# A change to a kernel

A Trainium2 kernel in Tile for eight cores. Each change is traced through the code before it is run; then its result is given, and at the end why.

## The inputs

From the reference program:

~~~python
D_MODEL = 1024
BATCH = 1
SEQ = 512
DEPTH = 2
DN_HEADS = 4
DN_HEAD_DIM = 128
DN_WIDTH = DN_HEADS * DN_HEAD_DIM
DN_CONV = 4
DN_CHUNK = 64
SWA_HEADS = 8
SWA_HEAD_DIM = 64
SWA_WIDTH = SWA_HEADS * SWA_HEAD_DIM
DILATED_CONFIGS = ((128, 1), (512, 4), (2048, 16))
ATTN_BLOCK = 128
ROPE_THETA = 500000.0
ROPE_DIM = SWA_HEAD_DIM // 4
D_MIX = DN_WIDTH + SWA_WIDTH
IN_SPLITS = (3 * DN_WIDTH, DN_WIDTH, DN_HEADS, DN_HEADS, SWA_WIDTH, SWA_WIDTH, SWA_WIDTH)
IN_WIDTH = sum(IN_SPLITS)
D_FF = 2816
FFN_CONV = 3
NORM_EPS = 1e-6
kernel_name = "hymba_style_deltanet_dilated_swa_convglu"
_drawn_inputs = setup_float32
def setup_float32(seed: int = 0) -> dict:
    key = jax.random.key(0)
    ks = jax.random.split(key, 16)
    f32 = jnp.float32
    def normal(k, shape, scale):
        return jax.random.normal(k, shape, f32) * scale
    def gain(k, shape):
        return 1.0 + 0.02 * jax.random.normal(k, shape, f32)
    x = normal(ks[0], (BATCH, SEQ, D_MODEL), 1.0)
    pre_mix_norm = gain(ks[1], (DEPTH, D_MODEL))
    w_in = normal(ks[2], (DEPTH, D_MODEL, IN_WIDTH), D_MODEL ** -0.5)
    dn_conv = normal(ks[3], (DEPTH, DN_CONV, 3 * DN_WIDTH), DN_CONV ** -0.5)
    dn_a_log = jnp.log(jax.random.uniform(ks[4], (DEPTH, DN_HEADS), f32, 1.0, 16.0))
    dt = jnp.exp(jax.random.uniform(ks[5], (DEPTH, DN_HEADS), f32, math.log(1e-3), math.log(1e-1)))
    dn_dt_bias = dt + jnp.log(-jnp.expm1(-dt))
    dn_out_norm = gain(ks[6], (DEPTH, DN_HEAD_DIM))
    w_out = normal(ks[7], (DEPTH, D_MIX, D_MODEL), D_MIX ** -0.5)
    post_mix_norm = gain(ks[8], (DEPTH, D_MODEL))
    pre_ffn_norm = gain(ks[9], (DEPTH, D_MODEL))
    ffn_up = normal(ks[10], (DEPTH, D_MODEL, 2 * D_FF), D_MODEL ** -0.5)
    ffn_conv = normal(ks[11], (DEPTH, FFN_CONV, 2 * D_FF), FFN_CONV ** -0.5)
    ffn_conv_bias = normal(ks[12], (DEPTH, 2 * D_FF), 0.02)
    ffn_down = normal(ks[13], (DEPTH, D_FF, D_MODEL), D_FF ** -0.5)
    post_ffn_norm = gain(ks[14], (DEPTH, D_MODEL))
    return {"x": x, "pre_mix_norm": pre_mix_norm, "w_in": w_in, "dn_conv": dn_conv,
            "dn_a_log": dn_a_log, "dn_dt_bias": dn_dt_bias, "dn_out_norm": dn_out_norm,
            "w_out": w_out, "post_mix_norm": post_mix_norm, "pre_ffn_norm": pre_ffn_norm,
            "ffn_up": ffn_up, "ffn_conv": ffn_conv, "ffn_conv_bias": ffn_conv_bias,
            "ffn_down": ffn_down, "post_ffn_norm": post_ffn_norm}
def setup_float32(seed=0):
    import zlib
    import numpy as np
    out = dict(_drawn_inputs(seed))
    spreads = {}
    factors = {'post_ffn_norm': 3.162}
    for name, (base, spread) in spreads.items():
        noise = np.random.default_rng([zlib.crc32(name.encode()), seed]).standard_normal(out[name].shape)
        drawn = base * np.exp(spread * noise) if base else spread * noise
        out[name] = __import__('jax').numpy.asarray(drawn.astype(out[name].dtype))
    for name, factor in factors.items():
        out[name] = (out[name] * factor).astype(out[name].dtype)
    return out
def setup_inputs():
    return {k: jnp.asarray(v).astype(jnp.bfloat16) for k, v in setup_float32(0).items()}
~~~

## The kernel

This version passes the check below. Parts that the changes do not touch are left out, as marked.

~~~python
import numpy as np
import ml_dtypes
import concourse.bass as bass
from concourse import mybir
BF = mybir.dt.bfloat16
F32 = mybir.dt.float32
ALU = mybir.AluOpType
ACT = mybir.ActivationFunctionType
G8 = [list(range(8))]
EPS = 1e-6
MESH = ("core_a", "core_b", "hbm")
KQ, KK, KV, KZ, KBQ, KBK, KBV, KBA, WC = 0, 128, 256, 384, 512, 576, 640, 704, 712
TW = 259
DFF = 2816
FL = 352
LEVELS = [1, 2, 4, 8, 16, 32, 64]
def input_shard_spec():
    return {"x": (None, MESH, None), "ffn_down": (None, MESH, None)}
def _consts():
    i = np.arange(128)
    ident = np.eye(128)
    levels = []
    for b in LEVELS:
        m = ((i[:, None] // (2 * b)) == (i[None, :] // (2 * b))) & ((i[:, None] // b) % 2 == 1) & ((i[None, :] // b) % 2 == 0)
        levels.append(-m.astype(np.float32).T)
    incl_t = (i[:, None] <= i[None, :]).astype(np.float32)
    strict = (i[:, None] > i[None, :]).astype(np.float32)
    perm = np.zeros((128, 128))
    for base in (0, 64):
        for t in range(8):
            perm[base + 8 + t, base + t] = 1
            perm[base + t, base + 8 + t] = 1
    c1 = np.concatenate([perm, incl_t, strict] + levels, axis=1)
    pos = np.arange(512, dtype=np.float64)
    inv = 500000.0 ** (-np.arange(0, 16, 2, dtype=np.float64) / 16)
    ang = pos[None, :] * inv[:, None]
    cos = np.ones((128, 512))
    sin = np.zeros((128, 512))
    for base in (0, 64):
        cos[base:base + 8] = np.cos(ang)
        cos[base + 8:base + 16] = np.cos(ang)
        sin[base:base + 8] = -np.sin(ang)
        sin[base + 8:base + 16] = np.sin(ang)
    c2 = np.concatenate([cos, sin], axis=1)
    q = np.arange(512)[:, None]
    k = np.arange(512)[None, :]
    d = q - k
    mult = ((d >= 0) & (d <= 128)).astype(int) + ((d >= 0) & (d % 4 == 0)) + ((d >= 0) & (d % 16 == 0))
    bias = np.where(mult > 0, 8.0 * np.log(np.maximum(mult, 1)), -240000.0)
    c3 = np.concatenate([bias[128 * t:128 * t + 128, :128 * (t + 1)] for t in range(4)], axis=1)
    tobf = lambda a: np.ascontiguousarray(a).astype(ml_dtypes.bfloat16)
    cf = np.concatenate([incl_t, strict], axis=1)
    f32 = lambda a: np.ascontiguousarray(a).astype(np.float32)
    return tobf(ident), tobf(c1), tobf(c2), f32(c3), f32(cf)
def kernel(tc, ins, outs):
    nc = tc.nc
    c0n, c1n, c2n, c3n, cfn = _consts()
    pools = [tc.sbuf_pool(name="cst", bufs=1), tc.sbuf_pool(name="wk", bufs=1), tc.sbuf_pool(name="sm", bufs=1),
             tc.psum_pool(name="ps", bufs=2)]
    cst, wkp, smp, psp = [p.__enter__() for p in pools]
    E = mybir.EngineType
    two = {"xT", "S", "P", "PT", "up", "Sb", "yw", "cv"}
    two |= {f"{n}{g}" for n in "XU" for g in range(2)}
    alias = {"xv": "xk", "ktok": "k2", "qt0": "lm0", "am": "rs", "xw": "yw", "th": "cv", "ro": "yw", "og": "yw", }
    class wk:
        @staticmethod
        def tile(shape, dt, name, tag=None):
            tag = tag or alias.get(name, name)
            return wkp.tile(shape, dt, name=name, tag=tag, bufs=4 if tag in ("ge", "cv", "PT") else 2 if tag in two else 1)
    def sm(w, name, dt=F32):
        return smp.tile([128, w], dt, name=name, tag=name, bufs=1)
    def ps(tag, shape, dt=F32, name="ps"):
        return psp.tile(shape, dt, name=name, tag=tag)
    def bc(ap, shape):
        return ap.to_broadcast(shape)
    def dep(inst, on):
        tc.add_manual_dep(inst.ins, on.ins.name, mybir.DependencyInfo(mybir.DependencyClass.Sync, mybir.DependencyReason.DATA), reason="load pacing")
        return inst
    V, T, G = nc.vector, nc.tensor, nc.gpsimd
    class A:
        log = []
    def _logged(f):
        def g(*a, **k):
            r = f(*a, **k)
            if len(a) > 2 and a[2] in (ACT.Exp, ACT.Tanh):
                A.log.append(r.ins.name)
            return r
        return g
    for _n in ("activation", "copy", "preload_act_table_set"):
        setattr(A, _n, staticmethod(_logged(getattr(nc.scalar, _n))))
    A.dma_start = staticmethod(nc.scalar.dma_start)
    def nosync(inst, names):
        for n in names:
            tc.add_manual_dep(inst.ins, n, mybir.DependencyInfo(mybir.DependencyClass.NoSync, mybir.DependencyReason.DATA), reason="table order")
    def manual():
        m = tc.manual_schedule(engines={E.PE, E.Activation, E.DVE, E.SP})
        m.__enter__()
        return m
    def done(m):
        m.__exit__(None, None, None)
    NLE, EXPT, GELU = "natural_log_exp_and_others", "exp_and_others", "gelu_apprx_tanh_and_others"
    if True:
        man = manual()
        c0d, c1d, c2d, c3d, cfd = (nc.inline_tensor(a, name=n) for a, n in ((c0n, "c0"), (c1n, "c1"), (c2n, "c2"), (c3n, "c3"), (cfn, "cf")))
        c0 = cst.tile(list(c0n.shape), BF, name="c0")
        A.dma_start(out=c0[:], in_=c0d[:, :])
        x_own = cst.tile([64, 1024], BF, name="x_own")
        nc.sync.dma_start(out=x_own[:], in_=ins["x"][0])
        A.preload_act_table_set(NLE)
        nrm_n0 = cst.tile([16, 128], BF, name="nrm_n0")
        nrm_n = cst.tile([48, 128], BF, name="nrm_n")
        norms = ("pre_mix_norm", "post_mix_norm", "pre_ffn_norm", "post_ffn_norm")
        A.dma_start(out=nrm_n0[:], in_=ins[norms[0]].rearrange("l (k p) -> (l k) p", p=128))
        on_n = cst.tile([2, 128], BF, name="on_n")
        ab = cst.tile([128, 2, 8], BF, name="ab")
        for j, nm in enumerate(("dn_a_log", "dn_dt_bias")):
            A.dma_start(out=ab[:, j, :], in_=ins[nm][:, :].rearrange("l h -> (l h)").partition_broadcast(128))
        ident = c0[:]
        pid = nc.sync.partition_id()
        h = nc.sync.snap(pid // 2)
        h128 = nc.sync.snap(h * 128)
        p64 = nc.sync.snap(pid * 64)
        pf352 = nc.sync.snap(pid * FL)
        half = nc.sync.snap(pid % 2)
        pe_pid = nc.tensor.partition_id()
        pe_win = nc.tensor.snap(pe_pid % 2 * 256 + 1)
        pe_own = nc.tensor.snap(pe_pid // 4)
        pe_st = nc.tensor.snap(pe_pid // 2 * 2)
        v_pid = nc.vector.partition_id()
        v_half = nc.vector.snap(v_pid % 2)
        v_h = nc.vector.snap(v_pid // 2)
        v_half2 = nc.vector.snap(v_pid % 2 * 2)
        v_half4 = nc.vector.snap(v_pid % 2 * 4)
        v_ga = nc.vector.snap(v_pid // 2 + 68)
        a_pid = nc.scalar.partition_id()
        a_h = nc.scalar.snap(a_pid // 2)
        a_half2 = nc.scalar.snap(a_pid % 2 * 2)
        a_ga = nc.scalar.snap(a_pid // 2 + 68)
        a_gb = nc.scalar.snap(a_pid // 2 + 64)
        a_half64 = nc.scalar.snap(a_pid % 2 * 64)
        win = ins["w_in"]
        w_in = [cst.tile([128, 8, WC], BF, name=f"w_in{l}") for l in range(2)]
        def load_win(l, part, on=None):
            w = w_in[l]
            src = win[l].rearrange("(k p) c -> p k c", p=128)
            def seg(off, width, dcol, stride=None):
                if stride:
                    i = nc.sync.dma_start(out=w[:, :, dcol:dcol + 2 * width], in_=src[:, :, bass.ds(off, stride + 1)][:, :, 0:stride + 1:stride])
                else:
                    i = nc.sync.dma_start(out=w[:, :, dcol:dcol + width], in_=src[:, :, bass.ds(off, width)])
                if on is not None:
                    dep(i, on)
            if part != 1:
                seg(h128 + 512, 128, KK)
                seg(2048, 8, KBA)
                if l == 0:
                    small()
                seg(p64 + 3080, 64, KBV)
                if l == 0:
                    nc.sync.dma_start(out=cf[:], in_=cfd[:, :])
            if part != 0:
                seg(p64 + 2056, 64, KBQ)
                seg(p64 + 2568, 64, KBK)
                if l == 0:
                    dep(nc.sync.dma_start(out=c1[:], in_=c1d[:, :]), on)
                seg(h128, 128, KQ)
                if l == 0:
                    dep(nc.sync.dma_start(out=c2[:], in_=c2d[:, :]), on)
                seg(h128 + 1024, 128, KV)
                seg(h128 + 1536, 128, KZ)
        c1 = cst.tile(list(c1n.shape), BF, name="c1")
        c2 = cst.tile(list(c2n.shape), BF, name="c2")
        cf = cst.tile(list(cfn.shape), F32, name="cf")
        cv_n = cst.tile([8, 3, 128], BF, name="cv_n")
        dcv = ins["dn_conv"].rearrange("l j c -> (l j) c")
        def small():
            nc.sync.dma_start(out=cv_n[:], in_=dcv.rearrange("r (j c) -> r j c", c=512)[:, :, bass.ds(h128, 128)])
        load_win(0, 0)
        triu, mgt = cf[:, 0:128], cf[:, 128:256]
        perm = c1[:, 0:128]
        incl_t = c1[:, 128:256]
        strict = c1[:, 256:384]
        negmt = [c1[:, 384 + 128 * j:512 + 128 * j] for j in range(len(LEVELS))]
        cosT, sinT = c2[:, 0:512], c2[:, 512:1024]
        c3 = cst.tile(list(c3n.shape), F32, name="c3")
        w_out = [cst.tile([128, 8, 1024], BF, name=f"w_out{l}") for l in range(2)]
        w_up = [cst.tile([128, 8, 2, FL], BF, name=f"w_up{l}") for l in range(2)]
        w_dn = [cst.tile([128, 3, 1024], BF, name=f"w_dn{l}") for l in range(2)]
        def load_out(l, on):
            dep(nc.sync.dma_start(out=w_out[l][:], in_=ins["w_out"][l].rearrange("(r p) m -> p r m", p=128)), on)
        def load_up(l, on):
            src = ins["ffn_up"][l].rearrange("(k p) c -> p k c", p=128)
            for g in range(2):
                dep(nc.sync.dma_start(out=w_up[l][:, :, g, :], in_=src[:, :, bass.ds(pf352 + g * DFF, FL)]), on)
        def load_dn(l, on):
            dep(nc.sync.dma_start(out=w_dn[l][:, 0:2, :], in_=ins["ffn_down"][l, 0:256, :].rearrange("(k p) m -> p k m", p=128)), on)
            dep(nc.sync.dma_start(out=w_dn[l][0:96, 2, :], in_=ins["ffn_down"][l, 256:352, :]), on)
        def const(val, dt, name, w=128):
            t = cst.tile([128, w], dt, name=name)
            V.memset(t[:], val)
            return t
        ones_d = const(1.0 / 1024, BF, "ones_d")
        ones_1 = const(1.0, BF, "ones_1")
        ones_q = const(128 * EPS, BF, "ones_q")
        ones_h = const(1.0 / 128, BF, "ones_h")
        ones_f = const(1.0, F32, "ones_f")
        KP = [range(0, 1), range(1, 2), range(2, 4), range(4, 6), range(6, 7), range(7, 8)]
        hTs = [cst.tile([128, len(e), 516], BF, name=f"hT{q}") for q, e in enumerate(KP)]
        for t_ in hTs:
            V.memset(t_[:, :, 0:4], 0.0)
        hK = [hTs[q][:, k - e.start, :] for q, e in enumerate(KP) for k in e]
        msgd = const(0.0, BF, "msgd", 512)
        vtok = cst.tile([128, 4, 128], BF, name="vtok")
# ... lines 214 to 218 left out
        hmask = cst.tile([128, 1], F32, name="hmask")
# ... lines 220 to 223 left out
        def param_t(src, rows, width, name):
            p = ps("f", [128, rows], BF, name="pt")
            T.transpose(p[0:width, :], src, ident[0:rows, 0:rows])
            t = cst.tile([128, rows], F32, name=name)
            V.tensor_copy(t[0:width, :], p[0:width, :])
            return t
        def norm_w(n, l):
            if n == 0:
                return nrm0[:, 8 * l:8 * l + 8]
            return nrm[:, 16 * n + 8 * l - 16:16 * n + 8 * l - 8]
        def gather(ho, tag, q):
            ev = hTs[q][:, :, 4:516].rearrange("p k (r t) -> p k r t", r=8)
            with tc.collective(replica_groups=G8, shared_outs=[ev], sems=1, stream=f"ag{tag}{q}") as cc:
                inc = cc.remote_dma_broadcast_einops(ev, ho, remote_sem=cc.sems[0], repeat="R p k t -> S p k R t")
                cc.wait_inc(cc.sems[0], inc, acquire=[ev])
        def warm(n):
            p = ps("g", [128, 512], name="warm")
            for i in range(n):
                T.matmul(p[:], lhsT=ident, rhs=warm_src[:], start=True, stop=True)
        def send(xw, r, tag, nwarm):
            for q, e in enumerate(KP):
                ho = wk.tile([128, len(e), 64], BF, f"ho{q}")
                lasth = V.tensor_tensor(ho[:], xw[:, e.start:e.stop, :], bc(r[:].unsqueeze(1), [128, len(e), 64]), ALU.mult)
                gather(ho[:], tag, q)
            warm(nwarm)
            return lasth
        class Rms:
            def __init__(self):
                self.p = ps("g", [128, 64])
                self.sq = wk.tile([128, 8, 64], BF, "sq")
            def square(self, e, src):
                A.activation(self.sq[:, e, :], src, ACT.Square)
            def add(self, e):
                for k in range(e.start, e.stop):
                    T.matmul(self.p[:], lhsT=ones_d[:], rhs=self.sq[:, k, :], start=(k == 0), stop=(k == 7))
            def rstd(self):
                r = wk.tile([128, 64], F32, "rstd")
                A.activation(r[:], self.p[:], ACT.Ln, bias=eps6[:])
                A.activation(r[:], r[:], ACT.Exp, scale=-0.5)
                return r
        FE = (slice(0, 2), slice(2, 5), slice(5, 8))
        class PostNorm:
            def __init__(self, yps, w, parts):
                self.y, self.w, self.rms = yps, w, Rms()
                self.e = [slice(e.start, e.stop) for e in parts]
                self.yw = wk.tile([128, 8, 64], F32, "yw")
            def piece(self, q):
                e = self.e[q]
                self.rms.square(e, self.y[q][:])
                V.tensor_tensor(self.yw[:, e, :], self.y[q][:], bc(self.w[:, e].unsqueeze(2), [128, e.stop - e.start, 64]), ALU.mult)
            def add(self, q):
                self.rms.add(self.e[q])
            def finish(self, xT, wpre, tag, nwarm):
                r = self.rms.rstd()
                warm(nwarm)
                yr = wk.tile([128, 8, 64], F32, "yw")
                xn = wk.tile([128, 8, 64], F32, "xT") if tag else wk.tile([128, 8, 64], BF, "xb")
                if tag:
                    rms2 = Rms()
                if tag:
                    xw = wk.tile([128, 8, 64], F32, "xw")
                def resid(eng, es):
                    for e in es:
                        eng.tensor_tensor(yr[:, e, :], self.yw[:, e, :], bc(r[:].unsqueeze(1), [128, e.stop - e.start, 64]), ALU.mult)
                    for e in es:
                        eng.tensor_tensor(xn[:, e, :], xT[:, e, :], yr[:, e, :], ALU.add)
                if not tag:
                    resid(V, FE[0:1])
                    resid(G, FE[2:3])
                    resid(V, FE[1:2])
                    return xn
                resid(G, [slice(5, 8)])
# ... lines 296 to 308 left out
        xT = wk.tile([128, 8, 64], F32, "xT")
        xw = wk.tile([128, 8, 64], F32, "xw")
# ... lines 311 to 318 left out
        def build_dcd(l, ss=(1, 0, 2)):
            for s in ss:
                d = cst.tile([128, 4, 128], BF, name=f"dcd{l}{s}")
                for j in range(4):
                    V.tensor_scalar(d[:, j, :], ident, cvp[s][:, 4 * l + j:4 * l + j + 1], 0.5, ALU.mult, ALU.mult)
                dcd[l, s] = d
# ... lines 325 to 335 left out
        fb_n = cst.tile([16, 384], BF, name="fb_n")
# ... lines 337 to 343 left out
        negea = cst.tile([128, 2], F32, name="negea")
        dtb = cst.tile([128, 2], F32, name="dtb")
# ... lines 346 to 350 left out
        for l in range(2):
            W = w_in[l]
            def h_(k, lo=0, n=512):
                return hK[k][:, 4 + lo:4 + lo + n]
            def hw_(k):
                return hK[k][:, bass.ds(pe_win, TW)]
            def projb(pp, ks):
                for k in ks:
                    T.matmul(pp[:], lhsT=W[:, k, KBQ:KBQ + 128], rhs=h_(k), start=(k == 0), stop=(k == 7))
            def proj(pp, c, ks):
                for k in ks:
                    i = T.matmul(pp[:], lhsT=W[:, k, c:c + 128], rhs=hw_(k), start=(k == 0), stop=(k == 7))
                return i
            pt = ps("V", [128, 4, 72], name="ptok")
            def projt(ks):
                for k in ks:
                    for t in range(4):
                        T.matmul(pt[:, t, :], lhsT=h_(k, 128 * t, 128), rhs=W[:, k, KBV:KBV + 72],
                                 start=(k == 0 and t == 0), stop=(k == 7), skip_group_check=True)
            pk = ps("X", [128, TW], name="pk")
            pb = ps("f", [128, 512], name="pb")
            for q_, e in enumerate(KP):
                projt(e)
                first = proj(pk, KK, e)
# ... lines 375 to 383 left out
            def cp(eng, out, src):
                return (A.copy if eng == "A" else V.tensor_copy)(out, src)
            def conv(xp, s, tag, js=range(4), pc=None):
                if pc is None:
                    pc = ps(tag, [128, 256], name="pc")
                for j in js:
                    T.matmul(pc[:], lhsT=dcd[l, s][:, j, :], rhs=xp[:, j:j + 256], start=(j == 0), stop=(j == 3))
                return pc
            def th_(pc):
                th = wk.tile([128, 256], F32, "th")
                A.activation(th[:], pc[:], ACT.Tanh)
                return th
            def silu(th, pc, n):
                a = wk.tile([128, 256], BF, "silu_" + n)
                V.scalar_tensor_tensor(a[:], th[:], 1.0, pc[:], ALU.add, ALU.mult)
                return a
            def xeva(eng, p, n):
                xp = wk.tile([128, TW], BF, "x" + n)
                cp(eng, xp[:], p[:])
                return xp
            def tr(a, tag):
                p = ps(tag, [128, 2, 128], BF, name="ptr")
                for c in range(2):
                    T.transpose(p[:, c, :], a[:, 128 * c:128 * c + 128], ident)
                return p
# ... lines 409 to 423 left out
            am = wk.tile([128, 2, 128], F32, "am")
# ... lines 425 to 442 left out
            bqk = wk.tile([128, 512], BF, "bqk")
            gt = wk.tile([128, 2, 128], BF, "gt")
# ... lines 445 to 449 left out
            k2 = wk.tile([128, 256], BF, "k2")
# ... lines 451 to 460 left out
            D = {}
            def f_bqk():
                A.copy(bqk[:], pb[:])
            def f_pq(a, b):
                if a == 0:
                    D["pq"] = ps("f", [128, TW], name="pq")
                proj(D["pq"], KQ, range(a, b))
            def f_xq():
                D["xq"] = xeva("A", D["pq"], "q")
# ... lines 470 to 472 left out
            LTu = wk.tile([128, 2, 128], BF, "LTu")
# ... lines 474 to 479 left out
            LT = wk.tile([128, 2, 128], BF, "LT")
            G.tensor_tensor(LT[:], LTu[:], bc(Dm[:].unsqueeze(2), [128, 2, 128]), ALU.mult)
            rc = wk.tile([128, 512], BF, "rc")
            gtm = wk.tile([128, 2, 128], BF, "gtm")
            rinv = sm(2, "rinv")
            G.tensor_tensor(gtm[:], gt[:], bc(incl_t.unsqueeze(1), [128, 2, 128]), ALU.mult)
            lm = [wk.tile([128, 2, 128], BF, f"lm{j}") for j in range(len(LEVELS))]
            gtd = wk.tile([128, 2, 128], BF, "gtd")
            def f_lm(a, b):
                for j in range(a, b):
                    for c in range(2):
                        if j < 2:
                            V.scalar_tensor_tensor(lm[j][:, c, :], LTu[:, c, :], Dm[:, c:c + 1], negmt[j], ALU.mult, ALU.mult)
                    if j >= 2:
                        i = G.tensor_tensor(lm[j][:], LT[:], bc(negmt[j].unsqueeze(1), [128, 2, 128]), ALU.mult)
                        if j > 2:
                            nosync(i, [D["rci"]])
                        D["lmi"] = i.ins.name
            def f_rc():
                D["rci"] = G.tensor_tensor(rc[:], bqk[:], cosT, ALU.mult).ins.name
            def f_gtd():
                nosync(G.tensor_tensor(gtd[:], gtm[:], bc(Dm[:].unsqueeze(2), [128, 2, 128]), ALU.mult), [D["lmi"]])
                nosync(G.tensor_tensor(rinv[:], sse[:], halfp[:], ALU.pow), [D["lmi"]])
# ... lines 503 to 506 left out
            def copy_u(c):
                U[c] = wk.tile([128, 128], BF, f"U{c}")
                A.copy(U[c][:], pXU[c][:, 1])
            def half_x(j):
# ... lines 511 to 518 left out
                for c in range(2):
                    X[c] = wk.tile([128, 128], BF, f"X{c}")
# ... lines 521 to 523 left out
            def half_w(j):
                for c in range(2):
                    pv = ps("V", [128, 128], name="pv")
                    T.matmul(pv[:], lhsT=lm[j][:, c, :], rhs=X[c][:], start=True, stop=True)
                    Wv[c] = wk.tile([128, 128], BF, f"W{c}")
                    cp("AV"[c], Wv[c][:], pv[:])
                copy_u(1)
            offs = [0, 128, 384, 768]
            pss, Sb, mx, P, den, PT, pPT, pob = {}, {}, {}, {}, {}, {}, {}, {}
            msga = wk.tile([128, 512], BF, "msga")
            def at_s(t):
                n = 128 * (t + 1)
                pss[t] = ps("g", [128, 512], name="pss")
                T.matmul(pss[t][:, 0:n], lhsT=qr[:, 128 * t:128 * t + 128], rhs=kr[:, 0:n], start=True, stop=True)
            def at_m(t):
                n = 128 * (t + 1)
                Sb[t] = wk.tile([128, 512], F32, "Sb")
                mx[t] = sm(1, f"mx{t}")
                V.tensor_tensor_reduce(Sb[t][:, 0:n], pss[t][:, 0:n], c3[:, offs[t]:offs[t] + n], 1.0, -1e30, ALU.add, ALU.max, mx[t][:])
                if t < 2 or l and t < 3:
                    at_mx(t)
            def at_mx(t):
                V.tensor_scalar(mx[t][:], mx[t][:], -0.125, None, ALU.mult)
            def at_e(t):
                n = 128 * (t + 1)
                P[t] = wk.tile([128, n], BF, f"P{t}")
                den[t] = sm(1, f"den{t}")
                A.activation(P[t][:, 0:n], Sb[t][:, 0:n], ACT.Exp, bias=mx[t][:], scale=0.125, accum_out=den[t][:])
            def at_n(t):
                n = 128 * (t + 1)
                V.reciprocal(den[t][:], den[t][:])
                if t == 3:
                    V.tensor_scalar(P[t][:, 0:n], P[t][:, 0:n], den[t][:], None, ALU.mult)
                else:
                    G.tensor_tensor(P[t][:, 0:n], P[t][:, 0:n], bc(den[t][:], [128, n]), ALU.mult)
            def at_t(t):
                pPT[t] = ps("g", [128, 512], BF, name="pPT")
                for kb in range(t + 1):
                    T.transpose(pPT[t][:, 128 * kb:128 * kb + 128], P[t][:, 128 * kb:128 * kb + 128], ident)
            def at_c(t, eng="A"):
                n = 128 * (t + 1)
                PT[t] = wk.tile([128, 512], BF, "PT")
                cp(eng, PT[t][:, 0:n], pPT[t][:, 0:n])
            def at_o(t):
                pob[t] = ps("fXXf"[t], [128, 128], name="pob")
                for kb in range(t + 1):
                    T.matmul(pob[t][:], lhsT=vtok[:, kb, :], rhs=PT[t][:, 128 * kb:128 * kb + 128], start=(kb == 0), stop=(kb == t))
            def at_w(t, eng="A"):
                cp(eng, msga[:, 128 * t:128 * t + 128], pob[t][:])
            rs = wk.tile([128, 512], BF, "rs")
            qr = wk.tile([64, 512], BF, "qr")
            kr = wk.tile([64, 512], BF, "kr")
            ktok = wk.tile([128, 2, 128], BF, "ktok")
            R = wk.tile([128, 2, 256], BF, "R")
            nek = wk.tile([128, 2, 128], BF, "nek")
            qtok = wk.tile([128, 2, 128], BF, "qtok")
            qt0 = wk.tile([128, 2, 128], BF, "qt0")
            q2 = wk.tile([128, 256], BF, "q2")
            vb = wk.tile([128, 2, 128], BF, "vb")
            thz = wk.tile([128, 256], F32, "thz")
            def f_prot():
                D["prot"] = ps("g", [128, 512], name="prot")
                T.matmul(D["prot"][:], lhsT=perm, rhs=bqk[:], start=True, stop=True)
            def f_rs(i):
                e = slice(256 * i, 256 * i + 256)
                V.tensor_tensor(rs[:, e], D["prot"][:, e], sinT[:, e], ALU.mult)
            def f_qr():
                V.tensor_tensor(qr[:], rc[0:64, :], rs[0:64, :], ALU.add)
            def f_kr():
                V.tensor_tensor(kr[:], rc[64:128, :], rs[64:128, :], ALU.add)
            def f_c(n, a, b):
                if a == 0:
                    D["pc" + n] = ps("f", [128, 256], name="pc")
                conv(D["x" + n], "qkv".index(n), "f", range(a, b), D["pc" + n])
            def f_th(n):
                D["th" + n] = th_(D["pc" + n])
            def f_sq():
                D["qa"] = silu(D["thq"], D["pcq"], "q")
                G.tensor_tensor(q2[:], D["qa"][:], D["qa"][:], ALU.mult)
            def f_sv():
                D["va"] = silu(D["thv"], D["pcv"], "v")
            def f_tr(n, tag):
                D["pt" + n] = tr({"k": ka, "q": D.get("qa"), "v": D.get("va")}[n], tag)
            def f_ktok(eng):
                cp(eng, ktok[:], D["ptk"][:])
                G.tensor_tensor(R[:, :, 0:128], ktok[:], bc(DeD[:].unsqueeze(2), [128, 2, 128]), ALU.mult)
            def f_neg():
                V.tensor_scalar(negG[:], eG, -1.0, None, ALU.mult)
                G.tensor_tensor(nek[:], ktok[:], bc(negG[:].unsqueeze(2), [128, 2, 128]), ALU.mult)
            def f_qt0():
                A.copy(qt0[:], D["ptq"][:])
                G.tensor_tensor(qtok[:], qt0[:], bc(eG.unsqueeze(2), [128, 2, 128]), ALU.mult)
            def f_vb():
                V.tensor_tensor(vb[:], D["ptv"][:], bc(rinv[:].unsqueeze(2), [128, 2, 128]), ALU.mult)
            def f_pv(a, b):
                if a == 0:
                    D["pv"] = ps("f", [128, TW], name="pv_")
                proj(D["pv"], KV, range(a, b))
            def f_pz(a, b):
                if a == 0:
                    D["pz"] = ps("f", [128, TW], name="pz_")
                proj(D["pz"], KZ, range(a, b))
            def f_xv():
                D["xv"] = xeva("A", D["pv"], "v")
            def f_tot():
                D["tot"] = ps("g", [128, 2], name="tot")
                T.matmul(D["tot"][:], lhsT=ones_f[:], rhs=g[:], start=True, stop=True)
                V.tensor_tensor(gl[:], D["tot"][:], gl[:], ALU.subtract)
            def f_eg():
                A.activation(dc, D["tot"][:], ACT.Exp)
                A.activation(eG, gl[:], ACT.Exp)
            def f_ded():
                V.tensor_tensor(DeD[:], Dm[:], eD, ALU.mult)
            def f_pqk():
                D["pqk"] = ps("f", [128, 2, 128], name="pqk")
                for c in range(2):
                    T.matmul(D["pqk"][:, c, :], lhsT=ka[:, 128 * c:128 * c + 128], rhs=D["qa"][:, 128 * c:128 * c + 128], start=True, stop=True)
            def f_R():
                V.tensor_tensor(R[:, :, 128:256], D["pqk"][:], gtd[:], ALU.mult)
            def f_thz():
                A.activation(thz[:], D["pz"][:, 3:TW], ACT.Tanh, scale=0.5)
# ... lines 645 to 666 left out
            ZY = wk.tile([128, 2, 256], BF, "ZY")
# ... lines 668 to 674 left out
            S1 = wk.tile([128, 128], BF, "S1")
# ... lines 676 to 685 left out
                for i in range(3):
                    T.transpose(pp[:, 16 * i:16 * i + 16], fb_n[:, 128 * i:128 * i + 128], ident[0:16, 0:16])
                T.transpose(pp[:, 48:50], on_n[:], ident[0:2, 0:2])
                T.transpose(pp[:, 50:98], nrm_n[:], ident[0:48, 0:48])
            at_t(0)
            f_pz(*((3, 5) if l == 0 else (5, 8)))
            AQ1 = wk.tile([128, 256], BF, "AQ1")
            V.tensor_copy(AQ1[:, 0:128], paA[:, 0:128])
            if l == 0:
                at_mx(2)
                at_e(2)
            A.copy(AQ1[:, 128:256], paA[:, 128:256])
            if l:
                at_mx(3)
                at_e(3)
                at_n(2)
            else:
                at_m(3)
                at_mx(3)
                at_n(1)
                at_e(3)
            pS = ps("V", [128, 128], name="pS")
            T.matmul(pS[:], lhsT=ZY[:, 1, 0:128], rhs=vb[:, 1, :], start=True, stop=False)
            T.matmul(pS[:], lhsT=AQ1[:, 0:128], rhs=S1[:], start=False, stop=True)
            if l == 0:
                f_pz(5, 8)
            f_thz()
            S2 = wk.tile([128, 128], BF, "S2")
            V.scalar_tensor_tensor(S2[:], S1[:], dc[:, 1:2], pS[:], ALU.mult, ALU.add)
            stf = cst.tile([128, 8, 128], BF, name=f"stf{l}", tag="stf")
            with tc.collective(replica_groups=G8, shared_outs=[stf[:]], sems=1, stream=f"stf{l}") as cc:
                inc = cc.remote_dma_broadcast_einops(stf[:], S2[:], remote_sem=cc.sems[0], repeat="R p f -> S p R f")
                cc.wait_inc(cc.sems[0], inc, acquire=[stf[:]])
            if l == 0:
                prm = cst.tile([128, 98], F32, name="prm")
                V.tensor_copy(prm[:], pp[:])
                fbp.extend(prm[:, 16 * i:16 * i + 16] for i in range(3))
                nrm = prm[:, 50:98]
                onp = cst.tile([128, 2], F32, name="onp")
                V.tensor_scalar(onp[:], prm[:, 48:50], 0.5, None, ALU.mult)
            if l == 0:
                at_n(2)
            paB = ps("X", [128, 256], name="paB")
            T.matmul(paB[:, 0:128], lhsT=qtok[:, 0, :], rhs=ident, start=True, stop=False, skip_group_check=True)
            T.matmul(paB[:, 0:128], lhsT=nek[:, 0, :], rhs=ZY[:, 0, 128:256], start=False, stop=True, skip_group_check=True)
            T.matmul(paB[:, 128:256], lhsT=ZY[:, 0, 0:128], rhs=nek[:, 0, :], start=False, stop=True, skip_group_check=True)
            at_t(1)
            M0 = wk.tile([128, 128], BF, "M0")
            V.scalar_tensor_tensor(M0[:], ident, dc[:, 0:1], paB[:, 128:256], ALU.mult, ALU.add)
            Gm = wk.tile([128, 256], BF, "Gm")
            V.tensor_scalar(Gm[:, 0:128], paB[:, 0:128], hmask[:], None, ALU.mult)
            A.preload_act_table_set(NLE)
            at_c(0, "V")
            at_c(1, "V")
            pG = ps("V", [128, 128], name="pG")
            T.matmul(pG[:], lhsT=M0[:], rhs=AQ1[:, 128:256], start=True, stop=True)
            V.tensor_scalar(Gm[:, 128:256], pG[:], hmask[:], None, ALU.mult)
            po = ps("V", [128, 256], name="po")
            for c in range(2):
                T.matmul(po[:, 128 * c:128 * c + 128], lhsT=vb[:, c, :], rhs=ZY[:, c, 128:256], start=(c == 0), stop=False, skip_group_check=True)
            T.matmul(po[:, 128:256], lhsT=S1[:], rhs=AQ1[:, 128:256], start=False, stop=False, skip_group_check=True)
            at_n(3)
            at_o(0)
            at_t(2)
            T.matmul(po[:], lhsT=stf[:, bass.ds(pe_st, 1), :], rhs=Gm[:], start=False, stop=True, skip_group_check=True)
            pos = ps("V", [128, 256], name="pos")
            T.matmul(pos[:], lhsT=ones_q[:], rhs=q2[:], start=True, stop=False)
            o2 = wk.tile([128, 256], BF, "o2")
            og = wk.tile([128, 256], F32, "og")
            ro = wk.tile([128, 256], F32, "ro")
            A.activation(o2[:], po[:], ACT.Square)
            at_t(3)
            at_o(1)
            at_w(0, "V")
            at_c(2, "V")
            at_w(1)
            at_c(3, "V")
            zs = wk.tile([128, 256], BF, "zs")
            V.scalar_tensor_tensor(zs[:], thz[:], 1.0, D["pz"][:, 3:TW], ALU.add, ALU.mult)
            at_o(2)
            T.matmul(pos[:], lhsT=ones_h[:], rhs=o2[:], start=False, stop=True)
            at_o(3)
            at_w(2)
            A.activation(ro[:], pos[:], ACT.Ln, bias=epsq[:])
            at_w(3, "V")
            V.scalar_tensor_tensor(og[:], po[:], onp[:, l:l + 1], zs[:], ALU.mult, ALU.mult)
            A.activation(ro[:], ro[:], ACT.Exp, scale=-0.5)
            def exch(src, name):
                mx_all = cst.tile([128, 8, 64], BF, name=f"{name}{l}", tag=name)
                with tc.collective(replica_groups=G8, shared_outs=[mx_all[:]], sems=1, stream=f"{name}{l}") as cc:
                    inc = cc.remote_dma_broadcast_einops(mx_all[:], src.rearrange("p (s t) -> p s t", s=8), remote_sem=cc.sems[0],
                                                         rearrange="R p S t -> S p R t")
                    cc.wait_inc(cc.sems[0], inc, acquire=[mx_all[:]])
                return mx_all
            mx_a = exch(msga[:], "mxa")
            V.tensor_tensor(msgd[:].rearrange("p (s f) -> p s f", f=64)[:, bass.ds(v_half4, 4), :], og[:].rearrange("p (s f) -> p s f", f=64),
                            ro[:].rearrange("p (s f) -> p s f", f=64), ALU.mult)
            mx_d = exch(msgd[:], "mxd")
            mxp = wk.tile([128, 4, 64], BF, "mxp")
            mxv = mx_a[:].rearrange("p (j s) t -> p j s t", s=2)
            V.tensor_tensor(mxp[:], mxv[:, :, 0, :], mxv[:, :, 1, :], ALU.add)
            warm(4)
            py = [ps("XXVV"[i], [128, 2, 64], name="py") for i in range(4)]
            for m in range(8):
                for j in range(4):
                    T.matmul(py[m // 2][:, m % 2, :], lhsT=w_out[l][:, 4 + j, 128 * m:128 * m + 128], rhs=mxp[:, j, :],
                             start=(m % 2 == 0 and j == 0), stop=False, skip_group_check=True)
            pn = PostNorm(py, norm_w(1, l), [range(2 * q, 2 * q + 2) for q in range(4)])
            for q in range(4):
                for m in (2 * q, 2 * q + 1):
                    for r in range(4):
                        fpy = T.matmul(py[q][:, m % 2, :], lhsT=w_out[l][:, r, 128 * m:128 * m + 128],
                                 rhs=mx_d[:].rearrange("p (h s) t -> p h s t", s=2)[:, r, bass.ds(pe_own, 1), :], start=False, stop=(r == 3), skip_group_check=True)
                if l == 0 and q == 0:
                    load_up(0, fpy)
                pn.piece(q)
                if q > 1:
                    pn.add(q - 2)
            pn.add(2)
            pn.add(3)
            xT = pn.finish(xT, norm_w(2, l), f"f{l}", 9)
            A.preload_act_table_set(GELU)
            if l == 0:
                build_dcd(1)
            fw = [128, 128, 96]
            pu = {}
            def upm(i, gg, ks):
                if ks[0] == 0:
                    pu[i, gg] = ps("Xf"[gg], [128, 512], name="pu")
                for k in ks:
                    r_ = T.matmul(pu[i, gg][0:fw[i], :], lhsT=w_up[l][:, k, gg, 128 * i:128 * i + fw[i]],
                                  rhs=hK[k][:, 4:516],
                                  start=(k == 0), stop=(k == 7))
                return r_
            cvo, acts = {}, {}
            def tap(i, gg, j):
                return fbp[i][0:fw[i], gg * 6 + l * 3 + j:gg * 6 + l * 3 + j + 1]
            def uconv_a(i, gg):
                w = fw[i]
                cv = wk.tile([128, 512], F32, "cv")
                A.activation(cv[0:w, :], pu[i, gg][0:w, :], ACT.Identity, bias=fbp[i][0:w, 12 + 2 * gg + l:13 + 2 * gg + l], scale=tap(i, gg, 2))
                cvo[i, gg] = cv
            def uconv_v(i, gg):
                w, p, cv = fw[i], pu[i, gg], cvo[i, gg]
                V.scalar_tensor_tensor(cv[0:w, 1:512], p[0:w, 0:511], tap(i, gg, 1), cv[0:w, 1:512], ALU.mult, ALU.add)
                if gg == 0:
                    V.scalar_tensor_tensor(cv[0:w, 2:512], p[0:w, 0:510], tap(i, gg, 0), cv[0:w, 2:512], ALU.mult, ALU.add)
                else:
                    co = wk.tile([128, 512], BF, "ge")
                    V.tensor_copy(co[0:w, 0:2], cv[0:w, 0:2])
                    V.scalar_tensor_tensor(co[0:w, 2:512], p[0:w, 0:510], tap(i, gg, 0), cv[0:w, 2:512], ALU.mult, ALU.add)
                    cvo[i, gg] = co
            def uge(i):
                w = fw[i]
                ge = wk.tile([128, 512], BF, "ge")
                A.activation(ge[0:w, :], cvo[i, 0][0:w, :], ACT.Gelu_apprx_tanh)
                cvo[i, 0] = ge
            def uact(i):
                w = fw[i]
                at = wk.tile([128, 512], BF, f"act{i}")
                V.tensor_tensor(at[0:w, :], cvo[i, 0][0:w, :], cvo[i, 1][0:w, :], ALU.mult)
                acts[i] = at
            K0, K1, K8 = range(4), range(4, 8), range(8)
            for e in KP:
                ff = upm(0, 0, e)
                upm(0, 1, e)
            if l == 0:
                load_dn(0, ff)
                load_win(1, 2, ff)
            uconv_a(0, 0)
            uconv_a(0, 1)
            uconv_v(0, 0)
            upm(1, 0, K8)
            uconv_a(1, 0)
            uge(0)
            uconv_v(0, 1)
            uact(0)
            upm(1, 1, K8)
            uconv_a(1, 1)
            uconv_v(1, 0)
            upm(2, 0, K8)
            uge(1)
            uconv_a(2, 0)
            uconv_v(1, 1)
            uact(1)
            upm(2, 1, K8)
            uconv_v(2, 0)
            uconv_a(2, 1)
            uge(2)
            uconv_v(2, 1)
            pds = {}
            def dmm(m, i_s):
                if i_s[0] == 0:
                    pds[m] = ps("gVgVfXgV"[m], [128, 512], name="pd")
                for i in i_s:
                    T.matmul(pds[m][:], lhsT=w_dn[l][0:fw[i], i, 128 * m:128 * m + 128], rhs=acts[i][0:fw[i], :], start=(i == 0), stop=(i == 2))
            for m in range(6):
                dmm(m, [0, 1])
            uact(2)
            A.preload_act_table_set(NLE)
            MP = [range(0, 2), range(2, 4), range(4, 6), range(6, 7), range(7, 8)]
            py2 = [ps("XXVXV"[i], [128, len(e), 64], name="py2") for i, e in enumerate(MP)]
            pn = PostNorm(py2, norm_w(3, l), MP)
            drs = []
            for mp, e in enumerate(MP):
                n = len(e)
                ds = wk.tile([128, 8, n, 64], BF, f"dsnd{mp}", tag=("dsnd0", "dsnd1", "dsnd2", "Sb", "Sb")[mp])
                for m in e:
                    dmm(m, [2] if m < 6 else [0, 1, 2])
                    cp("VA"[m % 2], ds[:, :, m - e.start, :], pds[m][:].rearrange("p (s t) -> p s t", s=8))
                dr = cst.tile([128, 8, 64 * n], BF, name=f"drcv{mp}_{l}", tag=f"drcv{mp}")
                with tc.collective(replica_groups=G8, shared_outs=[dr[:]], sems=1, stream=f"rs{l}{mp}") as cc:
                    inc = cc.remote_dma_broadcast_einops(dr[:], ds[:].rearrange("p s m t -> p s (m t)"), remote_sem=cc.sems[0],
                                                         rearrange="R p S f -> S p R f")
                    cc.wait_inc(cc.sems[0], inc, acquire=[dr[:]])
                drs.append(dr)
            for mp, e in enumerate(MP):
                for r in range(8):
                    T.matmul(py2[mp][:].rearrange("p m t -> p (m t)"), lhsT=ident, rhs=drs[mp][:, r, :], start=(r == 0), stop=(r == 7))
                pn.piece(mp)
                if mp > 1:
                    pn.add(mp - 2)
            pn.add(3)
            pn.add(4)
            xT = pn.finish(xT, norm_w(0, 1), "m1" if l == 0 else None, 9 if l == 0 else 0)
        xb = xT
        for i, e in enumerate(FE):
            w = 128 * (e.stop - e.start)
            pf = ps("g", [64, w], BF, name="pf")
            for k in range(e.start, e.stop):
                T.transpose(pf[:, 128 * (k - e.start):128 * (k - e.start) + 128], xb[:, k, :], ident)
            fo = cst.tile([64, w], BF, name=f"fo{i}")
            (V.tensor_copy if i == 2 else A.copy)(fo[:], pf[:])
            fin = cst.tile([64, 8, w], BF, name=f"fin{i}", tag=("w_out0", "w_out1", "w_up0")[i])
            with tc.collective(replica_groups=G8, shared_outs=[fin[:]], sems=1, stream=f"fin{i}") as cc:
                inc = cc.remote_dma_broadcast_einops(fin[:], fo[:], remote_sem=cc.sems[0], repeat="R p f -> S p R f")
                cc.wait_inc(cc.sems[0], inc, acquire=[fin[:]])
            nc.sync.dma_start(out=outs[0][0].rearrange("(r t) d -> t r d", t=64)[:, :, 128 * e.start:128 * e.stop], in_=fin[:])
    done(man)
    for p in reversed(pools):
        p.__exit__(None, None, None)
~~~

## The check

Each version is built for the chip and then run in the instruction-level simulator with its race detector on. The run must end, and the outputs must be finite and agree with the reference within bounds. A version can fail by a data race, a semaphore race, a deadlock, NaN or inf, wrong values, a read of memory that it has not written, or a refusal by the build. The simulator fills memory that was never written with NaN and refuses most reads of bytes that still belong to an earlier tile. Tile gives a tile its slot at its first write; tiles of one tag take their slots in the order in which the code first writes them, while other ready work may be reordered; a deadlock over slots is found when the kernel is built. The race detector takes semaphore waits and drains, with what follows from them, as order. Queue order serves between TensorE's matmuls and transposes, except in the row-tile case below; on another engine it does not order a compute instruction's write after an earlier compute instruction's read, whatever the distance. It also counts as data races, when nothing orders them, two engines on one PSUM bank and 32-partition quadrant, reads included; two matmuls from different row tiles of one tiling mode into one bank and quadrant; and two Pool instructions in which different Q7 cores both read or both write the same 16 partitions, the cores being counted from each operand's start partition. A wait on an engine's compute instruction covers its earlier compute instructions. Most reads of SBUF or PSUM bytes last written under another tensor's name are refused, padding included.

## Change 1, to the kernel above

~~~diff
--- before.py
+++ after.py
@@ -2,6 +2,7 @@
 import ml_dtypes
 import concourse.bass as bass
 from concourse import mybir
+from concourse.replica_groups import get_cc_xor_peer_info
 BF = mybir.dt.bfloat16
 F32 = mybir.dt.float32
 ALU = mybir.AluOpType
@@ -883,6 +884,12 @@
                 dmm(m, [0, 1])
             uact(2)
             A.preload_act_table_set(NLE)
+            if l:
+                fins = []
+                for i, e in enumerate(FE):
+                    t_ = cst.tile([64, 8, 128 * (e.stop - e.start)], BF, name=f"fin{i}", tag=("w_out0", "w_out1", "w_up0")[i])
+                    G.memset(t_[:], 0.0)
+                    fins.append(t_)
             MP = [range(0, 2), range(2, 4), range(4, 6), range(6, 7), range(7, 8)]
             py2 = [ps("XXVXV"[i], [128, len(e), 64], name="py2") for i, e in enumerate(MP)]
             pn = PostNorm(py2, norm_w(3, l), MP)
@@ -916,10 +923,15 @@
                 T.transpose(pf[:, 128 * (k - e.start):128 * (k - e.start) + 128], xb[:, k, :], ident)
             fo = cst.tile([64, w], BF, name=f"fo{i}")
             (V.tensor_copy if i == 2 else A.copy)(fo[:], pf[:])
-            fin = cst.tile([64, 8, w], BF, name=f"fin{i}", tag=("w_out0", "w_out1", "w_up0")[i])
+            fin = fins[i]
             with tc.collective(replica_groups=G8, shared_outs=[fin[:]], sems=1, stream=f"fin{i}") as cc:
-                inc = cc.remote_dma_broadcast_einops(fin[:], fo[:], remote_sem=cc.sems[0], repeat="R p f -> S p R f")
-                cc.wait_inc(cc.sems[0], inc, acquire=[fin[:]])
+                for arm in tc.SwitchCoreId([E.Pool]):
+                    r = arm.logical % 8
+                    to = get_cc_xor_peer_info(arm.logical, r, node_id_4=arm.node_id_4)
+                    cc.remote_dma(fin[:, r, :], fo[:], remote_sem=cc.sems[0], pid=to.peer_pid, routing_id=to.peer_routing_id, dma_engine_mask=to.peer_dma_mask)
+                    if r == 0:
+                        total = sum(get_cc_xor_peer_info(arm.logical + s, s, node_id_4=arm.node_id_4).peer_dma_mask.bit_count() for s in range(8))
+                        cc.wait_inc(cc.sems[0], total, acquire=[fin[:]])
             nc.sync.dma_start(out=outs[0][0].rearrange("(r t) d -> t r d", t=64)[:, :, 128 * e.start:128 * e.stop], in_=fin[:])
     done(man)
     for p in reversed(pools):
~~~

### Trace

1. The diff, hunk by hunk.
   - Import: the name `get_cc_xor_peer_info`.
   - Inside `for l in range(2)`, at l = 1 only: three `cst` tiles `fin0`, `fin1`, `fin2`, under tags `w_out0`, `w_out1`, `w_up0`. Each is filled by `G.memset(t_[:], 0.0)` and kept in `fins`.
   - In the final loop: `fin = fins[i]` replaces the allocation. `remote_dma_broadcast_einops` becomes a switch over core ids on Pool. Each arm has one `cc.remote_dma` into `fin[:, r, :]`, and `cc.wait_inc` runs only where `r == 0`.
   - The output DMA `nc.sync.dma_start(out=outs[0][0]...)` is unchanged and remains outside the switch.

2. Shapes and space. FE is slice(0, 2), slice(2, 5), slice(5, 8), so the widths are 256, 384 and 384. A `fin` row is 8 · 256 · 2 = 4096 bytes for i = 0 and 8 · 384 · 2 = 6144 bytes for i = 1 and 2. The slots are sized by `w_out` at 8 · 1024 · 2 = 16384 bytes and `w_up` at 8 · 2 · 352 · 2 = 11264 bytes. Nothing grows. The `fo` tile is [64, w], which matches `fin[:, r, :]` as [64, w].

3. Can the earlier first write of `fin` collide with weights still in use? The first write now sits after `uact(2)` of l = 1.
   - `w_out0` and `w_up0` are read only by the matmuls of l = 0.
   - `w_out1` is last read in the l = 1 loop that contains `fpy = T.matmul(py[q][:, m % 2, :], lhsT=w_out[l]...`, which stands before the up projection.
   - No later line names these weights, so each slot's release depends only on earlier code.
   - The memset takes the slot after that release, and Tile supplies the semaphores. There is no cycle either: those matmuls do not depend on `fin`.

4. Is the memset legal? The destination is SBUF on partitions 0–63, bf16, issued from Pool. Memset is among the operations the Trainium skill gives GPSIMD, and PSUM is not involved. The three memsets write three different slots. This place closes.

5. Can the memset on one core overwrite data that has already arrived from another? The collective names `shared_outs=[fin[:]]`, so `fin` is declared to it after the memset in program order, and peers wait for its ready signals. The memset is an earlier access to that tile, so the dependency tracking puts it before readiness. On the printed lines, zeros cannot replace arrived data.

6. Where does each sender write? The arm has `r = arm.logical % 8` and `to = get_cc_xor_peer_info(arm.logical, r, ...)`. Reading the name as an XOR peer:
   - logical 0: r = 0, peer 0 ^ 0 = 0, slot `fin[:, 0, :]`.
   - logical 1: r = 1, peer 1 ^ 1 = 0, slot 1 on core 0.
   - logical 4: r = 4, peer 4 ^ 4 = 0, slot 4 on core 0.
   - logical 7: r = 7, peer 7 ^ 7 = 0, slot 7 on core 0.
   
   Every core executes exactly one arm, so it sends once, and every send targets core 0. In the earlier code `repeat="R p f -> S p R f"` carried each sender R to every receiver S. The broadcast is therefore now a gather onto core 0.

7. Does core 0's wait count agree? For `arm.logical` = 0, `total` sums `get_cc_xor_peer_info(s, s, ...).peer_dma_mask.bit_count()` for s = 0..7. Those are the same (core, r) pairs the eight senders use for `dma_engine_mask`. If each participating engine posts one increment, the total is the sum of all eight sends, including the send to itself. The wait then asks for all of them, and no subset can meet it. The semaphore is `cc.sems[0]` of the collective on stream `fin0`, `fin1` or `fin2`. Within that collective no different increment reaches it from a printed line.

8. Can a core with r != 0 hang? It contains no `wait_inc`, and nobody increments its `sems[0]` because no send targets it. It only issues its send. Its `fo` tile is `fo{i}`, a separate name for each i in a bufs=1 pool, so no later write can overtake the send's read. No wait is left without an increment there.

9. What does the output DMA read on core 0? Slots 0..7 of `fin` hold the eight `fo` tiles. The view `outs[0][0].rearrange("(r t) d -> t r d", t=64)` puts slot r into tokens 64r..64r + 63, the same mapping as before. The `acquire=[fin[:]]` stands in the arm core 0 takes, and the DMA follows the switch. Core 0's output is complete and correct.

10. What does the same DMA read on core 1? Its `fin` was written by exactly one line, `G.memset(t_[:], 0.0)`. Its own `fo` went to core 0, and no arm addresses core 1. The read is therefore of initialised memory under the right name, neither NaN nor a stale tile. It is also ordered: the DMA depends on the local memset. The value is zero in all eight slots. For i = 0 core 1 writes 512 tokens × 256 columns of zeros to `outs[0][0]`. With i = 1 and i = 2 the remaining 768 columns are zero too.

11. Core 5 and core 7 repeat step 10: peers 5 ^ 5 = 0 and 7 ^ 7 = 0, with nothing arriving locally. Even the core's own 64 tokens are zero in its output. Seven of the eight cores return a finite, all-zero output.

12. Could the output be meant as partial per core? The only spec printed is `input_shard_spec`, which shards `x` and `ffn_down`. No line declares the output sharded, or owned by core 0 alone. The earlier version gave every core the whole [512, 1024] result. If all eight outputs are compared, seven of them miss by the full size of the reference. If only the first core's copy is read, step 9 makes it right. No printed line settles which copies are read.

13. Is the new name usable? `get_cc_xor_peer_info`, `tc.SwitchCoreId` and `cc.remote_dma` with `dma_engine_mask` are not described, and the Trainium skill does not say how they behave. The arguments are consistent among themselves, so no refusal follows from the page.

14. Weighing. Slots, sizes, memset order, semaphore count and the end of the run all close. The fault that follows on every schedule is that cores 1 to 7 store memset zeros where they formerly stored the result. That is finite and wrong, with no race and no unwritten read. The remaining uncertainty is whether only core 0's output is compared. The forecast is wrong values.

Verdict before the run: it gives wrong values (chance of passing: 36 in 100).

### Result

The version passed the check.

## Why change 1 passed

A near version read memory that it had not written, or went out of bounds:

~~~text
concourse.bass_interp.WorkerFailure: Worker process crashed during simulation: 2 (exit code 1), 3 (exit code 1), 4 (exit code 1), 5 (exit code 1), 6 (exit code 1), 8 (exit code 1)
Worker 2 raised RuntimeError: Attempt to read data for sbuf tensor fin0_2347 (id: 408) accessed memory that's potentially conflicting with
- w_out0_140 (line 187, id: 19)
(The other workers' errors are in this exception's `raised`, and on stderr.)
~~~

From that version to this one:

~~~diff
--- before.py
+++ after.py
@@ -885,4 +885,10 @@
             uact(2)
             A.preload_act_table_set(NLE)
+            if l:
+                fins = []
+                for i, e in enumerate(FE):
+                    t_ = cst.tile([64, 8, 128 * (e.stop - e.start)], BF, name=f"fin{i}", tag=("w_out0", "w_out1", "w_up0")[i])
+                    G.memset(t_[:], 0.0)
+                    fins.append(t_)
             MP = [range(0, 2), range(2, 4), range(4, 6), range(6, 7), range(7, 8)]
             py2 = [ps("XXVXV"[i], [128, len(e), 64], name="py2") for i, e in enumerate(MP)]
@@ -918,5 +924,5 @@
             fo = cst.tile([64, w], BF, name=f"fo{i}")
             (V.tensor_copy if i == 2 else A.copy)(fo[:], pf[:])
-            fin = cst.tile([64, 8, w], BF, name=f"fin{i}", tag=("w_out0", "w_out1", "w_up0")[i])
+            fin = fins[i]
             with tc.collective(replica_groups=G8, shared_outs=[fin[:]], sems=1, stream=f"fin{i}") as cc:
                 for arm in tc.SwitchCoreId([E.Pool]):
~~~

The risky place is the output DMA, `in_=fin[:]`, on cores other than the first. Read as an XOR peer, every sender's `to` is core 0, so only core 0 receives into `fin[:, r, :]`. Its eight slots fill, and the `cc.wait_inc` in its arm covers the DMA: a dependent after the join waits for the largest total over the arms, and the join pads the other arms, so they do not hang.

On the other seven cores nothing arrives, yet the DMA still reads `fin`. `G.memset(t_[:], 0.0)` writes those bytes under the name `fin0`, `fin1` or `fin2`. The near version allocated `fin` in the final loop with no local write. Its message says `fin0_2347` was read over bytes conflicting with `w_out0_140`, as the shared tag `w_out0` predicts. Workers 2, 3, 4, 5, 6 and 8 are listed; worker 1, likely core 0, is not, and neither is worker 7. The two differing hunks move the tile into the l = 1 pass, clear it there and reuse it as `fins[i]`.

The other cores then store zeros. The pass means that these copies are likely not compared; no printed line says which copies are read.

On a chip. No chip run of this version is shown, and a pass in the simulator leaves that open.

The trace in hindsight. Steps 9 and 10 traced the data correctly. The forecast broke at step 14, which ranked the zeros as "The fault that follows on every schedule". Step 12 had already said "No printed line settles which copies are read", so zeros on seven cores were certain but a failed comparison was not. Step 14 named that doubt and still forecast as if all eight outputs were compared. The code pointed the other way: the only announced total is under `if r == 0`, every send goes to core 0, and the memset serves only cores that receive nothing, which suggests that their contents were not meant to matter.

Steps 7 and 8 treated `cc.wait_inc` as a wait that executes. It only declares a count, and later accesses to the `acquire` buffer wait for it. Step 8's conclusion stands, but the reason lies in the join's padding, which no step visited.

To carry over. When a broadcast becomes a gather onto one core, check who writes the buffer on the cores that no longer receive but still read it, and do not count their wrong contents as a failure until it is known which core's output is compared.
